# A change to a kernel

A Trainium2 kernel in raw Bass. Each change is traced through the code before it is run; then its result is given, and at the end why.

## The inputs

From the reference program:

~~~python
D_MODEL = 1024
BATCH = 1
SEQ = 2048
DEPTH = 1
DEC_BATCH = 8
DEC_SEQ = 1
PAST_LEN = 8192
PAGE_SIZE = 128
MIX_WIDTH = D_MODEL
ATT_WIDTH = MIX_WIDTH // 2
SSM_WIDTH = MIX_WIDTH - ATT_WIDTH
HEAD_DIM = 64
N_ATT_HEADS = ATT_WIDTH // HEAD_DIM
SSM_GROUP_CH = 16
N_SSM_GROUPS = SSM_WIDTH // SSM_GROUP_CH
SSM_STATE = 64
IN_WIDTH = 3 * ATT_WIDTH + SSM_WIDTH
D_FF = 2816
CONV_W = 3
Q_BLOCK = 128
RMS_EPS = 1e-6
DT_MIN = 1e-3
DT_MAX = 1e-1
SB_BIAS_INIT = -6.0
kernel_name = "hymba_stickbreak_s5_convffn_step"
~~~

The reference program's inputs, by name, type and shape:

~~~text
x_prompt: float32 [1, 2048, 1024]
x_sample: float32 [8, 1, 1024]
cache_k: float32 [1, 640, 128, 8, 64]
cache_v: float32 [1, 640, 128, 8, 64]
state_ssm_re: float32 [1, 8, 32, 64]
state_ssm_im: float32 [1, 8, 32, 64]
state_ffn_conv: float32 [1, 8, 2, 2816]
page_table: int32 [8, 64]
g_pre_mix: float32 [1, 1024]
w_in: float32 [1, 1024, 2048]
sb_bias: float32 [1, 8]
g_att_out: float32 [1, 512]
lam_re: float32 [1, 32, 64]
lam_im: float32 [1, 32, 64]
log_dt: float32 [1, 32]
b_re: float32 [1, 32, 64, 16]
b_im: float32 [1, 32, 64, 16]
c_re: float32 [1, 32, 16, 64]
c_im: float32 [1, 32, 16, 64]
d_skip: float32 [1, 32, 16]
w_glu: float32 [1, 512, 512]
g_ssm_out: float32 [1, 512]
w_out: float32 [1, 1024, 1024]
g_post_mix: float32 [1, 1024]
g_pre_ffn: float32 [1, 1024]
w_gate: float32 [1, 1024, 2816]
w_up: float32 [1, 1024, 2816]
conv_w: float32 [1, 3, 2816]
conv_b: float32 [1, 2816]
w_down: float32 [1, 2816, 1024]
g_post_ffn: float32 [1, 1024]
~~~

## The kernel

This version passes the check below. Parts that the changes do not touch are left out, as marked.

~~~python
import math
from contextlib import ExitStack
import concourse.bass as bass
from concourse import mybir
F32 = mybir.dt.float32
F32R = mybir.dt.float32r
I32 = mybir.dt.int32
ALU = mybir.AluOpType
ACT = mybir.ActivationFunctionType
AX = mybir.AxisListType
P = 128
D = 1024
KD = D // P
T = 2048
NS = 8
NT = T + NS
H, HD = 8, 64
AW = H * HD
QT = AW // P
G, GC, NP = 32, 16, 64
PAIRS = G // 2
L = 8
NC = T // L
FF = 2816
FT = FF // P
PAGE = 128
NPG = 64
# ... lines 28 to 33 stand in the diff
GELU_SET = 11
class Stage:
    def __init__(self, nc, ctx, name):
        self.nc, self.ctx, self.name, self.signals = nc, ctx, name, []
        ctx.callback(self.end)
    def end(self):
        if self.signals:
            self.nc.clear_and_free_semaphores(self.signals)
            self.nc.all_engine_barrier()
    def sb(self, name, shape, dt=F32):
        return self.ctx.enter_context(self.nc.sbuf_tensor(f"{self.name}_{name}", shape, dt))
    def far(self, name, shape, dt=F32):
        return self.ctx.enter_context(self.nc.sbuf_tensor(f"{self.name}_{name}", shape, dt, side="right"))
    def ps(self, name, shape):
        return self.ctx.enter_context(self.nc.psum_tensor(f"{self.name}_{name}", shape, F32))
    def sem(self, name):
        self.signals.append(self.nc.alloc_semaphore(name=f"{self.name}_{name}"))
        return self.signals[-1]
    def sems(self, name, n):
        return [self.sem(f"{name}{i}") for i in range(n)]
# ... lines 54 to 57 left out
def stage_project(nc, A, keep, later):
    with ExitStack() as outer:
        mo = Stage(nc, outer, "project")
        xh, xl = mo.sb("xh", [P, KD, NT], F32R), mo.sb("xl", [P, KD, NT], F32R)
# ... lines 62 to 65 left out
def project_qku(nc, A, keep, xh, xl):
    with ExitStack() as ctx:
        m = Stage(nc, ctx, "qku")
        XS = 4
# ... lines 70 to 79 left out
        wh, wl = ({x: m.sb(f"w{x}{part}", [P, KD, P], F32R) for x in "qku"} for part in ("h", "l"))
        qu_sb = m.sb("qu_sb", [P, NT])
        bank = m.ps("bank", [P, 8, CH])
        s_rows = m.sb("s_rows", [P, 2, P])
        ident, mhalf, eps, sel = keep["ident"], keep["mhalf"], keep["eps"], keep["sel"]
        x_loaded = m.sems("x_loaded", XS)
        g_loaded = m.sem("g_loaded")
        squared, rms_steps, rms_ready = m.sem("squared"), m.sem("rms_steps"), m.sem("rms_ready")
        normed, turned, gained, x_hi, x_lo = (m.sem(n) for n in ("normed", "turned", "gained", "x_hi", "x_lo"))
        w_hi, w_lo = ({x: m.sem(f"w{x}_{part}") for x in "qku"} for part in ("hi", "lo"))
        w_loaded = {x: m.sem(f"w{x}_loaded") for x in "qku"}
# ... lines 91 to 94 left out
        consts, waited = m.sem("consts"), m.sem("waited")
# ... lines 96 to 102 left out
        K_BANK, T_BANK, S_BANK = 2, 4, 7
# ... lines 104 to 115 left out
                def load_x(t):
                    s, n, _ = place(t)
                    if t >= XS:
                        sp.wait_ge(turned, t - XS + 1)
                    src = x_p[t] if t < LASTX else A["x_sample"].rearrange("b o d -> (b o) d")
                    sp.dma_start(xt[0:n, s, :], src).then_inc(x_loaded[s], 16)
# ... lines 122 to 177 left out
                def split(x, i):
                    act.wait_ge(w_loaded[x], i * 16 + 16)
                    act.activation(wh[x][:], w[x][:], ACT.Copy).then_inc(w_hi[x], 1)
# ... lines 181 to 274 left out
                def split(x, i):
                    dve.wait_ge(w_hi[x], i + 1)
                    dve.tensor_tensor(wl[x][:], w[x][:], wh[x][:].bitcast(F32), ALU.subtract).then_inc(w_lo[x], 1)
# ... lines 278 to 441 left out
    return dict(m=m, raw=raw, c_raw=c_raw, ldt=ldt, b_raw=b_raw, cT=cT, dT=dT, lam=lam, sm=sm, e_base=e_base, ang=ang, cnt=cnt, sc=sc, rho8=rho8, pw=pw, pwd=pwd, bb=bb, CL=CL, tmp=tmp, turn_by=turn_by)
# ... lines 443 to 448 left out
        v_bank = m.ps("bank", [P, 4, AW])
        bank = m.ps("bank_pre", [P, 3, CH])
        ident = keep["ident"]
# ... lines 452 to 454 left out
        w_loaded, w_hi, w_lo = m.sems("w_loaded", KD), m.sem("w_hi"), m.sem("w_lo")
# ... lines 456 to 653 left out
        ident = keep["ident"]
# ... lines 655 to 665 left out
        BL = flat_rot.rearrange("p (r a q) -> p r a q", r=2, a=PAIRS)
# ... lines 667 to 675 left out
        bank = m.ps("bank2", [P, 8, CH])
# ... lines 677 to 683 left out
        s_ready, s_read, h_ready, y_ready, z_ready = (m.sem(n) for n in ("s_ready", "s_read", "h_ready", "y_ready", "z_ready"))
# ... lines 685 to 955 left out
PP = 2
# ... lines 957 to 963 left out
def stage_attention(nc, A, keep):
# ... lines 965 to 975 left out
    with ExitStack() as ctx:
        m = Stage(nc, ctx, "att")
        ident = keep["ident"]
        NX, NW, NZ = 4, 4, 5
# ... lines 980 to 1008 left out
        bank = m.ps("bank3", [P, 8, CH])
        O_B, S_B = NZ, 7
        row_loaded, waited = m.sem("row_loaded"), m.sem("waited")
# ... lines 1012 to 1035 left out
        QUAD = P // VG
# ... lines 1037 to 1064 left out
        with nc.Block() as block:
# ... lines 1066 to 1191 left out
                def split(b, c):
                    i = NCH - 1 - c
                    cs = slice(c * CH, (c + 1) * CH)
                    act.wait_ge(qk_loaded[i], 64 * (b + 1))
                    if not (isinstance(b, int) and b == 0):
                        act.wait_ge(z_ready, (b - 1) * NU + LAST[c] + 1)
                    act.activation(qhh[:, cs], qf[:, i, :], ACT.Copy).then_inc(qk_hi, 1)
                    act.activation(khl[:, cs], kf[:, i, :], ACT.Copy).then_inc(qk_hi, 1)
                    act.activation(kh1[0:HD, cs], kf[0:HD, i, :], ACT.Copy).then_inc(qk_hi, 1)
                    if c == NCH - 1:
                        act.wait_ge(wide_set, 2)
                        act.wait_ge(bias_now_ready, b + 1)
                    act.activation(qlb[HD:P, cs], wide[HD:P, :], ACT.Copy, scale=bias_now[HD:P, :]).then_inc(b_filled, 1)
# ... lines 1205 to 1294 left out
                def split(b, c):
                    i = NCH - 1 - c
                    cs, low = slice(c * CH, (c + 1) * CH), slice(HD, P)
                    dve.wait_ge(qk_hi, b * 3 * NCH + 3 * i + 3)
                    tt(qlb[0:HD, cs], qf[0:HD, i, :], qhh[0:HD, cs].bitcast(F32), ALU.subtract).then_inc(qk_lo, 1)
                    tt(khl[low, cs], kf[low, i, :], khl[low, cs].bitcast(F32), ALU.subtract).then_inc(qk_lo, 1)
# ... lines 1301 to 1377 left out
            def _(pe):
# ... lines 1379 to 1471 left out
                rounds(pe, round_)
                pe.wait_ge(logw_s, NS)
# ... lines 1474 to 1484 stand in the diff
            m = Stage(nc, ctx, "glu")
# ... lines 1486 to 1488 left out
            wo = m.sb("wo", [P, 2, D])
            wg, wgh, wgl = m.sb("wg", [P, QT, AW]), m.sb("wgh", [P, QT, AW], F32R), m.sb("wgl", [P, QT, AW], F32R)
            half = m.sb("half", [P, 2, CH])
            z_loaded, wg_loaded, wo_loaded = m.sems("z_loaded", NCH + 1), m.sems("wg_loaded", QT), m.sems("wo_loaded", 2)
            z0_loaded, z0_hi, z0_lo = m.sems("z0_loaded", QT), m.sem("z0_hi"), m.sem("z0_lo")
# ... lines 1494 to 1496 left out
            glu_ready, gate_ready, ss_ready = (m.sem(n) for n in ("glu_ready", "gate_ready", "ss_ready"))
            def chunk(tc):
                return (tc * CH, CH) if tc < NCH else (T, NS)
            with nc.Block() as block:
# ... lines 1501 to 1575 left out
                def _(dve):
# ... lines 1577 to 1587 left out
                    for tc in range(NCH + 1):
# ... lines 1589 to 1591 left out
                        for co in range(QT):
# ... lines 1593 to 1597 left out
                            dve.wait_ge(gate_ready, i + 1)
                            if tc < NCH:
                                t = o // NC
                                out = ssT[:, co, 0:T].rearrange("p (k t) -> p t k", t=L)[:, t:t + 2, :]
                                sig, z = (x.rearrange("p (t k) -> p t k", t=2) for x in (half[:, i % 2, :], zT[:, co, o:o + n]))
                            else:
                                out, sig, z = ssT[:, co, T:NT], half[:, i % 2, 0:n], zT[:, co, o:o + n]
                            dve.tensor_tensor(out, sig, z, ALU.mult).then_inc(ss_ready, 1)
                            if tc < NCH and co % 2 == 1:
                                k = i // 2
                                dve.wait_ge(wo_hi, k + 1)
# ... lines 1609 to 1617 stand in the diff
            sq = m.sb("sq", [P, KD, P])
            xr, y = m.sb("xr", [P, 2, D]), m.sb("y", [P, 2, D])
            junk = m.sb("junk", [P, D])
            xn = m.sb("xn", [P, D])
# ... lines 1622 to 1624 left out
            g_loaded, mix_loaded, x_loaded = m.sem("g_loaded"), m.sems("mix_loaded", 2), m.sems("x_loaded", 2)
            squared, sums_ready, sums_copied = m.sem("squared"), m.sem("sums_ready"), m.sem("sums_copied")
# ... lines 1627 to 1629 left out
            mix_hi, mix_lo, mixed, half_y = m.sem("mix_hi"), m.sem("mix_lo"), m.sem("mixed"), m.sem("half_y")
            y_ready, y_squared, y_scaled = m.sem("y_ready"), m.sem("y_squared"), m.sem("y_scaled")
            x1_ready, x1_squared, xn_ready, turned = m.sem("x1_ready"), m.sem("x1_squared"), m.sem("xn_ready"), m.sem("turned")
            xt_ready = m.sem("xt_ready")
            waited = m.sem("waited")
            x1_stored, xt_stored, one_set = m.sems("x1_stored", 2), m.sems("xt_stored", 2), m.sem("one_set")
            def rows(t):
                return NS if isinstance(t, int) and t == NTL - 1 else P
# ... lines 1638 to 1655 stand in the diff
                            sp.wait_ge(mixed, (t - 1) * 2)
                            sp.nop().then_inc(waited, 1)
                        for j, x in enumerate(("attT", "ssT")):
# ... lines 1659 to 1663 left out
                        sp.dma_start(xr[0:n, s, :], x).then_inc(x_loaded[s], 16)
                    def store_xt(t, s):
                        n = rows(t)
                        sp.wait_ge(xt_ready, t + 1)
                        sp.nop().then_inc(waited, 1)
                        sp.dma_start(A["xnT"].rearrange("(k p) n -> p k n", p=P)[:, :, bass.ds(t * P, n)], xt[:, s, :, 0:n]
                                     ).then_inc(xt_stored[s], 16)
                    load(0, 0)
                    load(1, 1)
# ... lines 1673 to 1680 stand in the diff
                        sp.nop().then_inc(waited, 1)
                        sp.dma_start(A["x1"][bass.ds(t * P, n), :], y[0:n, s, :]).then_inc(x1_stored[s], 16)
# ... lines 1683 to 1688 stand in the diff
                        sp.wait_ge(xt_stored[s], 16 * (NTL // 2 + 1 - s))
                @block.gpsimd
                def _(pool):
                    pool.memset(one[:], 1.0).then_inc(one_set, 1)
                    def norm(t, s, ready, summed, out, mean, width, done):
                        n = rows(t)
# ... lines 1695 to 1718 left out
                def _(act):
                    def prepare(t, s):
                        n = rows(t)
                        act.wait_ge(mix_loaded[s], 16 * (t + 2 - s))
                        if at_least(t, 1):
                            act.wait_ge(sums_ready, t)
                        act.activation(sq[:, :, 0:n], mix[:, s, :, 0:n], ACT.Square, scale=AW ** -0.5).then_inc(squared, 1)
# ... lines 1726 to 1736 stand in the diff
                            act.wait_ge(x1_stored[s], 8 * (t - s))
                        for j in range(2):
                            act.activation(y[0:n, s, j * CH:(j + 1) * CH], bank[0:n, j, :], ACT.Copy, scale=st[0:n, s, 2:3]
                                           ).then_inc(half_y, 1)
                        act.wait_ge(y_ready, t * 2 + 2)
# ... lines 1742 to 1751 left out
                def _(dve):
                    stt, tt = dve.scalar_tensor_tensor, dve.tensor_tensor
                    def prepare(t, s):
# ... lines 1755 to 1759 left out
                        tt(mixl[:, s, :, 0:n], mix[:, s, :, 0:n], mixh[:, s, :, 0:n].bitcast(F32), ALU.subtract).then_inc(mix_lo, 1)
                    def copy_sums(t, s):
                        n = rows(t)
                        dve.wait_ge(sums_ready, t + 1)
                        tt(st[0:n, s, 0:2], bank[0:n, 7, 0:2], one[0:n, :].to_broadcast([n, 2]), ALU.mult).then_inc(sums_copied, 1)
                    def gain(t, s):
                        n = rows(t)
                        dve.wait_ge(turned, t + 1)
                        if at_least(t, 2):
# ... lines 1769 to 1774 stand in the diff
                    copy_sums(0, 0)
                    def tile(t, s):
# ... lines 1777 to 1782 stand in the diff
                            dve.wait_ge(half_y, t * 2 + j + 1)
                            stt(y[0:n, s, c], bank[0:n, 2 + j, :], st[0:n, s, 3:4], y[0:n, s, c], ALU.mult, ALU.add).then_inc(y_ready, 1)
                        if before(t, NTL - 1):
                            copy_sums(t + 1, 1 - s)
                        dve.wait_ge(ry_ready, t + 1)
                        dve.wait_ge(y_ready, t * 2 + 2)
                        stt(y[0:n, s, :], y[0:n, s, :], st[0:n, s, 5:6], gpost[0:n, :], ALU.mult, ALU.mult).then_inc(y_scaled, 1)
                        dve.wait_ge(y_scaled, t + 1)
                        dve.wait_ge(x_loaded[s], 8 * (t + 2 - s))
                        tt(y[0:n, s, :], y[0:n, s, :], xr[0:n, s, :], ALU.add).then_inc(x1_ready, 1)
                        if at_least(t, 1):
                            gain(t - 1, 1 - s)
                        dve.wait_ge(rx_ready, t + 1)
# ... lines 1796 to 1801 stand in the diff
                        n = rows(t)
                        pe.wait_ge(folded, t + 1)
# ... lines 1804 to 1818 left out
                    def tile(t, s):
                        n = rows(t)
                        pe.wait_ge(mix_lo, t + 1)
                        for j in range(2):
                            if at_least(t, 1):
                                pe.wait_ge(y_ready if j else half_y, t * 2)
                            for c in range(2):
                                for k in range(j * QT, (j + 1) * QT):
                                    for q, (x, w) in enumerate(((mixh, woh), (mixh, wol), (mixl, woh))):
# ... lines 1828 to 1830 left out
                            if j == 0 and isinstance(t, int) and t == 0:
                                sums(t)
                        if before(t, NTL - 1):
# ... lines 1834 to 1857 stand in the diff
        xs = m.sb("xs", [P, KD, QUAD])
        gbuf = m.sb("gbuf", [P, 2, CW - 1 + CH])
# ... lines 1860 to 1888 stand in the diff
        s_saved, s_tapped, s_gelu, s_h = m.sem("s_saved"), m.sem("s_tapped"), m.sem("s_gelu"), m.sem("s_h")
        sd_loaded, sd_used, sd_upper, sd_summed, sd_placed = (
            m.sems("sd_loaded", 2), m.sem("sd_used"), m.sem("sd_upper"), m.sem("sd_summed"), m.sem("sd_placed"))
        s_squared, s_mean, s_r, s_scaled, s_y, s_x1, s_stored = (
            m.sem(n) for n in ("s_squared", "s_mean", "s_r", "s_scaled", "s_y", "s_x1", "s_stored"))
        down_ready, squared, mean_ready, r_ready = (m.sem(n) for n in ("down_ready", "squared", "mean_ready", "r_ready"))
        scaled, y_ready, x1_loaded, y_stored = (m.sems(n, TB) for n in ("scaled", "y_ready", "x1_loaded", "y_stored"))
        tails_turned, tails_copied, conv_stored = m.sem("tails_turned"), m.sem("tails_copied"), m.sem("conv_stored")
        waited = m.sem("waited")
        X_AT = 4
        NTG = (FT + GRP - 1) // GRP
        def blocks(eng, body):
            with eng.Fori(0, BL - 1) as b:
                body(b, False)
            body(LASTB, True)
        def channel_tiles(eng, b, body, unrolled):
# ... lines 1905 to 1908 left out
            with eng.Fori(0, FT // 2 - 1) as i:
# ... lines 1910 to 1913 left out
        def sample_tiles(f):
            return () if f == 0 else (0, 1) if f == 1 else (f,)
# ... lines 1916 to 1922 stand in the diff
                w_v = [A[x][0].rearrange("(k p) c -> p k c", p=P) for x in ("w_gate", "w_up")]
                def weights(j, f):
                    sp.dma_start(wf[:, j], w_v[j][:, :, bass.ds(f * P, P)]).then_inc(w_loaded[j], 16)
                def down_rows(b, f):
                    sp.wait_ge(wd_lo, b * FT + max(f - 1, 0))
                    if f < 2:
                        sp.nop().then_inc(waited, 1)
                        sp.wait_ge(x_lo, KD)
                        sp.wait_ge(y_stored[2 + f], 16 * b)
                        sp.nop().then_inc(waited, 1)
                    sp.dma_start(wdf[:, f % 2, :], A["w_down"][0, f * P:(f + 1) * P, :]).then_inc(wd_loaded[f % 2], 16)
                def sample_down_rows(f):
                    if f == 0:
                        sp.wait_ge(wd_lo, LASTB * FT)
                        for t in (2, 3):
                            sp.wait_ge(y_stored[t], 16 * LASTB)
                    elif f < FT - 2:
                        sp.wait_ge(sd_used, f)
                    else:
                        sp.wait_ge(s_made, FT)
                        for j in range(2):
                            sp.wait_ge(w_lo[j], BL * FT)
                    for p in range(2):
# ... lines 1946 to 1979 stand in the diff
                        sp.wait_ge(y_stored[0], 16 * LASTB)
                        for j in range(2):
                            sp.dma_start(w0_s[j], w_v[j][:, :, 0:P]).then_inc(w0_loaded, 16)
# ... lines 1983 to 2031 left out
            def _(pool):
# ... lines 2033 to 2053 left out
                def one_block(b, last):
                    if last:
                        norm_samples()
                    for t in range(TB):
                        norm(b, t)
                    pool.wait_ge(scaled[1], b + 1)
                    pool.wait_ge(x1_loaded[1], 16 * (b + 1))
                    pool.tensor_tensor(x1[1], fy[1], x1[1], ALU.add).then_inc(y_ready[1], 1)
# ... lines 2062 to 2072 stand in the diff
                        if f < 2:
                            pe.wait_ge(scaled[j], b)
                        else:
                            pe.wait_ge(used, b * FT + f - 1)
                        for k in range(KD):
                            if f == 0 and j == 0:
                                pe.wait_ge(x_lo, b * KD + k + 1)
                            for n, (w, x) in enumerate(((wh, xh), (wh, xl), (wl, xh))):
                                mm = pe.matmul(bank[:, first + f % 2, :], w[:, j, k, :], x[:, k, :],
                                               start=(k == 0 and n == 0), stop=(k == KD - 1 and n == 2))
                        mm.then_inc(done, 1)
                    def sample_channels(f):
# ... lines 2085 to 2093 left out
                        for j in range(2) if f == 0 else (None,):
                            cols = slice(0, 2 * P) if j is None else slice(j * P, (j + 1) * P)
                            for k in range(KD):
                                q = k % GRP
                                mm = pe.matmul(bank[q * QUAD:(q + 1) * QUAD, S_B + f % 2, cols], xs[:, k, :],
# ... lines 2099 to 2101 left out
                    def turn_samples(f):
                        pe.wait_ge(s_copied, f + 1)
                        for q in range(2):
                            mm = pe.matmul(bank[:, S_B + f % 2, S_G + q * NS:S_G + (q + 1) * NS], s_rows[:, f % 2, q, :],
                                           sel[:], start=True, stop=True, skip_group_check=True)
                        mm.then_inc(s_ready, 1)
                    def sample_down(f):
# ... lines 2109 to 2114 left out
                        for p in range(2):
                            w = wdf[:, p, :] if f < FT - 2 else stage[:, p * D:(p + 1) * D]
                            for c in range(2):
                                q = 2 * p + c
                                mm = pe.matmul(bank[q * QUAD:(q + 1) * QUAD, SD_B, :], hs[:, f + p, :], w[:, c * CH:(c + 1) * CH],
                                               start=(f == 0), stop=(f == FT - 2), skip_group_check=True)
                        mm.then_inc(sd_used, 2)
                    def turn_tails(c):
# ... lines 2123 to 2129 left out
                        for f in range(GRP * c, end):
                            mm = pe.transpose(bank[0:CW - 1 + NS, TL_B, (f % GRP) * P:(f % GRP + 1) * P], tails[:, f, :], ident[:])
                        mm.then_inc(tails_turned, 1)
                    for f in range(FT):
# ... lines 2134 to 2143 stand in the diff
                            turn_tails(f // GRP - 1)
                    for f in range(FT):
# ... lines 2146 to 2151 left out
                        for t in order:
# ... lines 2153 to 2168 left out
                            for n, (x, w) in enumerate(((hh, wdh), (hh, wdl), (hl, wdh))):
                                for c in range(2):
                                    mm = pe.matmul(bank[:, 2 * t + c, :], x[:, f, cols], w[:, sl, c * CH:(c + 1) * CH],
                                                   start=(f == 0 and n == 0), stop=(f == FT - 1 and n == 2))
                            if f == FT - 1:
# ... lines 2174 to 2184 stand in the diff
                def split_down(b, f):
                    act.wait_ge(wd_loaded[f % 2], wd_count(b, f))
# ... lines 2187 to 2193 stand in the diff
                    n = P * (min(GRP * (c + 1), FT) - GRP * c)
                    if c == 0:
                        for t in range(2):
                            act.wait_ge(y_stored[t], 16 * LASTB)
                        act.wait_ge(y_ready[3], LASTB)
                    act.wait_ge(tails_turned, c + 1)
                    act.activation(last_gates[:, c * GRP * P:c * GRP * P + n], bank[0:CW - 1 + NS, TL_B, 0:n], ACT.Copy
                                   ).then_inc(tails_copied, 1)
                def one_block(b, last):
# ... lines 2203 to 2239 left out
                    for f in range(2, FT):
# ... lines 2241 to 2243 left out
                        if f == X_AT and last:
# ... lines 2245 to 2248 left out
                            act.activation(xf[0:NS], y_s, ACT.Square, scale=D ** -0.5, accum_out=st[0:NS, TB, 0:1]).then_inc(s_squared, 1)
                            act.wait_ge(s_squared, 1)
                    for t in range(TB):
                        act.wait_ge(down_ready, b * TB + t + 1)
                        if not last:
                            act.wait_ge(x_lo, (b + 2) * KD)
                        act.wait_ge(squared, b * TB + t)
                        act.wait_ge(mean_ready, b * TB)
                        act.activation(xf[:], bank[:, 2 * t:2 * t + 2, :], ACT.Square, scale=D ** -0.5,
# ... lines 2258 to 2267 stand in the diff
                ts, tt, stt = dve.tensor_scalar, dve.tensor_tensor, dve.scalar_tensor_tensor
                def split(j, n):
                    dve.wait_ge(w_hi[j], n + 1)
                    tt(wl[:, j], wf[:, j], wh[:, j].bitcast(F32), ALU.subtract).then_inc(w_lo[j], 1)
                def split_down(b, f):
# ... lines 2273 to 2288 stand in the diff
                def one_block(b, last):
                    def taps(f, s, g, end):
                        at = bass.ds(f + s, 1)
                        one = lambda x: x[:, at].rearrange("p o n -> p (o n)")
                        p = one(prm)
                        tap = lambda k: p[:, TAP + k:TAP + k + 1]
                        gb, c = gbuf[:, s, :], conv[:, s, :]
                        dve.wait_ge(saved, g)
                        dve.wait_ge(tapped, g * CW)
                        ts(gb[:, 0:CW - 1], one(tails)[:, 0:CW - 1], 1.0, None, ALU.mult).then_inc(carried, 1)
# ... lines 2299 to 2374 left out
def hybrid_layer(nc, A):
    for name, shape in (("qT", [AW, NT]), ("kT", [AW, NT]), ("uT", [AW, NT]), ("zT", [AW, NT]), ("attT", [AW, NT]),
                        ("ssT", [AW, NT]), ("x1", [NT, D]), ("xnT", [D, NT])):
        A[name] = nc.dram_tensor(name + "_dram", shape, F32).ap()
    with ExitStack() as ctx:
        m = Stage(nc, ctx, "kept")
        keep = dict(ident=m.sb("ident", [P, P]), mhalf=m.sb("mhalf", [P, 1]), eps=m.sb("eps", [P, 1]), sel=m.sb("sel", [P, NS]))
        with ExitStack() as later:
# ... lines 2383 to 2390 stand in the diff
_OUTS = (("y_prompt", (1, T, D)), ("y_sample", (NS, 1, D)),
         ("k_prompt", (1, 1, T, H, HD)), ("v_prompt", (1, 1, T, H, HD)),
# ... lines 2393 to 2395 left out
         ("conv_prompt", (1, 1, 2, FF)), ("conv_sample", (1, NS, 2, FF)))
# ... lines 2397 to 2401 left out
    arrays, A = {}, {}
# ... lines 2403 to 2405 left out
        A[name] = nc.dram_tensor(f"in_{name}_dram", a.shape, mybir.dt.from_np(a.dtype), kind="ExternalInput").ap()
    for name, shape in _OUTS:
        A[name] = nc.dram_tensor(f"out_{name}_dram", shape, F32, kind="ExternalOutput").ap()
# ... lines 2409 to 2411 left out
~~~

## The check

Each version is built for the chip and then run in the instruction-level simulator with its race detector on. The run must end, and the outputs must be finite and agree with the reference within bounds. A version can fail by a data race, a semaphore race, a deadlock, NaN or inf, wrong values, a read of memory that it has not written, or a refusal by the build. The simulator fills memory that was never written with NaN and refuses most reads of bytes that still belong to an earlier tile. The race detector takes semaphore waits and drains, with what follows from them, as order. Queue order serves between TensorE's matmuls and transposes, except in the row-tile case below; on another engine it does not order a compute instruction's write after an earlier compute instruction's read, whatever the distance. It also counts as data races, when nothing orders them, two engines on one PSUM bank and 32-partition quadrant, reads included; two matmuls from different row tiles of one tiling mode into one bank and quadrant; and two Pool instructions in which different Q7 cores both read or both write the same 16 partitions, the cores being counted from each operand's start partition. A wait on an engine's compute instruction covers its earlier compute instructions. Most reads of SBUF or PSUM bytes last written under another tensor's name are refused, padding included.

## Change 1, to the kernel above

~~~diff
--- before.py
+++ after.py
@@ -28,6 +28,9 @@
 CH = 512
 GRP = 4
 QUAD = P // GRP
+CW = 3
+ROWS = NS * (CW - 1) + CW + 1
+TAP, BIAS = NS * (CW - 1), ROWS - 1
 NCH = T // CH
 EPS = 1e-6
 EXP_LN_SET = 6
@@ -1474,11 +1477,26 @@
                 for n in range(NKK):
                     samples_v(NS - 1, n, True)
                 finish_sequence(NS - 1)
-def stage_mix(nc, A, keep):
+def ffn_ahead(nc, ctx, bank):
+    m = Stage(nc, ctx, "ahead")
+    stage = m.far("stage", [P, 2 * KD * P + 2 * CH])
+    wdf = m.far("wdf", [P, 2, D])
+    wf = stage[:, 0:2 * KD * P].rearrange("p (j k c) -> p j k c", j=2, k=KD)
+    xf = stage[:, 2 * KD * P:].rearrange("p (z n) -> p z n", z=2)
+    x_slot = (xf[:, 0, :], xf[:, 1, :], wdf[:, 0, 0:CH], wdf[:, 1, 0:CH])
+    xh, xl = m.far("xh", [P, KD, CH], F32R), m.far("xl", [P, KD, CH], F32R)
+    wh, wl = m.far("wh", [P, 2, KD, P], F32R), m.far("wl", [P, 2, KD, P], F32R)
+    prm = m.far("prm", [P, FT, ROWS])
+    x_loaded, w_loaded = m.sems("x_loaded", 4), m.sems("w_loaded", 2)
+    x_hi, x_lo, w_hi, w_lo = m.sem("x_hi"), m.sem("x_lo"), m.sems("w_hi", 2), m.sems("w_lo", 2)
+    gate_ready, up_ready = m.sem("gate_ready"), m.sem("up_ready")
+    return dict(bank=bank, prm=prm, stage=stage, wdf=wdf, wf=wf, xf=xf, x_slot=x_slot, xh=xh, xl=xl, wh=wh, wl=wl, x_loaded=x_loaded,
+                w_loaded=w_loaded, x_hi=x_hi, x_lo=x_lo, w_hi=w_hi, w_lo=w_lo, gate_ready=gate_ready, up_ready=up_ready)
+def stage_mix(nc, A, keep, ahead):
+    bank = Stage(nc, ahead, "tail").ps("bank", [P, 8, CH])
     with ExitStack() as outer:
         mo = Stage(nc, outer, "mix")
         ident, mhalf, eps = keep["ident"], keep["mhalf"], keep["eps"]
-        bank = mo.ps("bank", [P, 8, CH])
         woh, wol = mo.sb("woh", [P, KD, D], F32R), mo.sb("wol", [P, KD, D], F32R)
         gm = mo.sb("gm", [P, KD])
         with ExitStack() as ctx:
@@ -1609,9 +1627,21 @@
                                 dve.tensor_tensor(wol[:, k, :], wo[:, k % 2, :], woh[:, k, :].bitcast(F32), ALU.subtract).then_inc(wo_lo, 1)
                             i += 1
                     dve.wait_ge(wo_lo, KD)
+        early = ffn_ahead(nc, ahead, bank)
         with ExitStack() as ctx:
             m = Stage(nc, ctx, "norm")
             NTL = T // P + 1
+            wf, x_slot, f_xh, f_xl, f_wh, f_wl, f_x_loaded, f_w_loaded, f_x_hi, f_x_lo, f_w_hi, f_w_lo, gate_ready, up_ready = (
+                early[x] for x in ("wf", "x_slot", "xh", "xl", "wh", "wl", "x_loaded", "w_loaded", "x_hi", "x_lo", "w_hi", "w_lo",
+                                   "gate_ready", "up_ready"))
+            rowbuf = m.sb("rowbuf", [P, 2, D])
+            rows_loaded, rows_turned, prm_ready = m.sems("rows_loaded", 2), m.sem("rows_turned"), m.sem("prm_ready")
+            prm = early["prm"]
+            NPC = 3
+            pieces = [(n * D, min(D, FF - n * D)) for n in range(NPC)]
+            row_tiles = [o // P for o, _ in pieces] + [FT]
+            W_AT = NTL - 3
+            X_HALF = KD // 2
             gpre, gpost = m.sb("gpre", [P, KD]), m.sb("gpost", [P, D])
             mix = m.sb("mix", [P, 2, KD, P])
             mixh, mixl = m.sb("mixh", [P, 2, KD, P], F32R), m.sb("mixl", [P, 2, KD, P], F32R)
@@ -1638,18 +1668,27 @@
             def tiles(eng, body):
                 for t in range(2):
                     body(t, t)
-                with eng.Fori(1, T // P // 2 - 1) as i:
+                with eng.Fori(1, T // P // 2 - 2) as i:
                     for s in range(2):
                         body(i * 2 + s, s)
-                for t in range(NTL - 3, NTL):
+                for t in range(NTL - 5, NTL):
                     body(t, t % 2)
             def at_least(t, n):
                 return not isinstance(t, int) or t >= n
             def before(t, n):
                 return not isinstance(t, int) or t < n
+            def now(t, n):
+                return isinstance(t, int) and t == n
             with nc.Block() as block:
                 @block.sync
                 def _(sp):
+                    w_v = [A[x][0].rearrange("(k p) c -> p k c", p=P) for x in ("w_gate", "w_up")]
+                    def ffn_weights(j, f):
+                        sp.dma_start(wf[:, j], w_v[j][:, :, f * P:(f + 1) * P]).then_inc(f_w_loaded[j], 16)
+                    def ffn_x(k):
+                        if k >= X_HALF:
+                            sp.wait_ge(f_x_lo, k - X_HALF + 1)
+                        sp.dma_start(x_slot[k % 4], A["xnT"][k * P:(k + 1) * P, 0:CH]).then_inc(f_x_loaded[k % 4], 16)
                     def load(t, s):
                         n = rows(t)
                         if at_least(t, 2):
@@ -1673,8 +1712,29 @@
                     with nc.allow_non_contiguous_dma(reason="a gain per partition"):
                         sp.dma_start(gpre[:], A["g_pre_ffn"].rearrange("o (k p) -> p (o k)", p=P)).then_inc(g_loaded, 16)
                     sp.dma_start(gpost[:], A["g_post_mix"].to_broadcast([P, D])).then_inc(g_loaded, 16)
+                    def load_rows(n):
+                        o, c = pieces[n]
+                        for r, x in ((0, A["state_ffn_conv"][0].rearrange("b w f -> (b w) f")), (TAP, A["conv_w"][0]), (BIAS, A["conv_b"])):
+                            sp.dma_start(rowbuf[r:r + x.shape[0], n % 2, 0:c], x[:, o:o + c]).then_inc(rows_loaded[n % 2], 16)
+                    for n in range(2):
+                        load_rows(n)
+                    for j in range(2):
+                        ffn_weights(j, 0)
                     def tile(t, s):
                         n = rows(t)
+                        if now(t, W_AT - 1):
+                            sp.wait_ge(rows_turned, row_tiles[1])
+                            load_rows(2)
+                            for slot in range(2):
+                                sp.wait_ge(xt_stored[slot], 16 * 2)
+                            for k in range(X_HALF):
+                                ffn_x(k)
+                        if now(t, W_AT):
+                            for k in range(X_HALF, KD):
+                                ffn_x(k)
+                        if now(t, W_AT + 1):
+                            sp.wait_ge(f_w_lo[0], 1)
+                            ffn_weights(0, 1)
                         if before(t, NTL - 2):
                             load(t + 2, s)
                         sp.wait_ge(x1_ready, t + 1)
@@ -1683,6 +1743,8 @@
                         if at_least(t, 1):
                             store_xt(t - 1, 1 - s)
                     tiles(sp, tile)
+                    sp.wait_ge(f_w_lo[1], 1)
+                    ffn_weights(1, 1)
                     store_xt(NTL - 1, 0)
                     for s in range(2):
                         sp.wait_ge(x1_stored[s], 16 * (NTL // 2 + 1 - s))
@@ -1726,11 +1788,25 @@
                         if at_least(t, 2):
                             act.wait_ge(mixed, (t - 1) * 2)
                         act.activation(mixh[:, s, :, 0:n], mix[:, s, :, 0:n], ACT.Copy).then_inc(mix_hi, 1)
+                    def ffn_split_w(j):
+                        act.wait_ge(f_w_loaded[j], 16)
+                        act.activation(f_wh[:, j], wf[:, j], ACT.Copy).then_inc(f_w_hi[j], 1)
+                    def ffn_split_x(k):
+                        act.wait_ge(f_x_loaded[k % 4], 16 * (k // 4 + 1))
+                        act.activation(f_xh[:, k, :], x_slot[k % 4], ACT.Copy).then_inc(f_x_hi, 1)
                     prepare(0, 0)
                     def tile(t, s):
                         n = rows(t)
                         if before(t, NTL - 1):
                             prepare(t + 1, 1 - s)
+                        if now(t, W_AT):
+                            ffn_split_w(0)
+                            for k in range(X_HALF):
+                                ffn_split_x(k)
+                        if now(t, W_AT + 1):
+                            for k in range(X_HALF, KD):
+                                ffn_split_x(k)
+                            ffn_split_w(1)
                         act.wait_ge(mixed, t * 2 + 1)
                         act.wait_ge(r_ready, t + 1)
                         if at_least(t, 2):
@@ -1769,6 +1845,12 @@
                             dve.wait_ge(xt_stored[s], 8 * (t - s))
                         tt(xt[:, s, :, 0:n], bank[:, 4:6, :].rearrange("p b (j t) -> p (b j) t", t=P)[:, :, 0:n],
                            gpre[:, :, None].to_broadcast([P, KD, n]), ALU.mult).then_inc(xt_ready, 1)
+                    def ffn_split_w(j):
+                        dve.wait_ge(f_w_hi[j], 1)
+                        tt(f_wl[:, j], wf[:, j], f_wh[:, j].bitcast(F32), ALU.subtract).then_inc(f_w_lo[j], 1)
+                    def ffn_split_x(k):
+                        dve.wait_ge(f_x_hi, k + 1)
+                        tt(f_xl[:, k, :], x_slot[k % 4], f_xh[:, k, :].bitcast(F32), ALU.subtract).then_inc(f_x_lo, 1)
                     prepare(0, 0)
                     dve.wait_ge(g_loaded, 32)
                     dve.wait_ge(one_set, 1)
@@ -1777,6 +1859,16 @@
                         n = rows(t)
                         if before(t, NTL - 1):
                             prepare(t + 1, 1 - s)
+                        if now(t, W_AT):
+                            ffn_split_w(0)
+                            for k in range(X_HALF):
+                                ffn_split_x(k)
+                        if now(t, W_AT + 1):
+                            for k in range(X_HALF, KD):
+                                ffn_split_x(k)
+                            ffn_split_w(1)
+                            dve.wait_ge(rows_turned, FT)
+                            dve.tensor_copy(prm[:], bank[:, 6, 0:FT * ROWS].rearrange("p (f r) -> p f r", r=ROWS)).then_inc(prm_ready, 1)
                         dve.wait_ge(mixed, t * 2 + 2)
                         for j in range(2):
                             c = slice(j * CH, (j + 1) * CH)
@@ -1796,6 +1888,7 @@
                         dve.tensor_scalar(xn[0:n, :], y[0:n, s, :], st[0:n, s, 7:8], None, ALU.mult).then_inc(xn_ready, 1)
                     tiles(dve, tile)
                     gain(NTL - 1, 0)
+                    dve.wait_ge(prm_ready, 1)
                 @block.tensor
                 def _(pe):
                     def sums(t):
@@ -1834,24 +1927,40 @@
                             sums(t + 1)
                         if at_least(t, 1):
                             turn(t - 1)
+                        for n in range(NPC):
+                            if now(t, NTL - 5 + n):
+                                turn_rows(n)
+                    def turn_rows(n):
+                        pe.wait_ge(rows_loaded[n % 2], 48 * (n // 2 + 1))
+                        for f in range(row_tiles[n], row_tiles[n + 1]):
+                            o = (f - row_tiles[n]) * P
+                            pe.transpose(bank[:, 6, f * ROWS:(f + 1) * ROWS], rowbuf[0:ROWS, n % 2, o:o + P], ident[0:ROWS, 0:ROWS]
+                                         ).then_inc(rows_turned, 1)
+                    def ffn_first(j, done):
+                        pe.wait_ge(f_w_lo[j], 1)
+                        for k in range(KD):
+                            pe.wait_ge(f_x_lo, k + 1)
+                            for n, (w, x) in enumerate(((f_wh, f_xh), (f_wh, f_xl), (f_wl, f_xh))):
+                                mm = pe.matmul(bank[:, 2 * j, :], w[:, j, k, :], x[:, k, :], start=(k == 0 and n == 0), stop=(k == KD - 1 and n == 2))
+                        mm.then_inc(done, 1)
                     tiles(pe, tile)
+                    pe.wait_ge(half_y, NTL * 2)
+                    ffn_first(0, gate_ready)
                     turn(NTL - 1)
-def stage_ffn(nc, A, keep):
+                    pe.wait_ge(y_ready, NTL * 2)
+                    ffn_first(1, up_ready)
+    return early
+def stage_ffn(nc, A, keep, early):
     with ExitStack() as ctx:
         m = Stage(nc, ctx, "ffn")
         ident, mhalf, eps, sel = keep["ident"], keep["mhalf"], keep["eps"], keep["sel"]
         BL = NCH
         TB = CH // P
-        CW = 3
-        ROWS = NS * (CW - 1) + CW + 1
-        TAP, BIAS = NS * (CW - 1), ROWS - 1
         LASTB = BL - 1
-        stage = m.sb("stage", [P, 2 * KD * P + 2 * CH])
-        wf = stage[:, 0:2 * KD * P].rearrange("p (j k c) -> p j k c", j=2, k=KD)
-        xf = stage[:, 2 * KD * P:].rearrange("p (z n) -> p z n", z=2)
-        xh, xl = m.sb("xh", [P, KD, CH], F32R), m.sb("xl", [P, KD, CH], F32R)
-        wh, wl = m.sb("wh", [P, 2, KD, P], F32R), m.sb("wl", [P, 2, KD, P], F32R)
-        wdf = m.sb("wdf", [P, 2, D])
+        bank, prm, stage, wdf, wf, xf, x_slot, xh, xl, wh, wl = (
+            early[x] for x in ("bank", "prm", "stage", "wdf", "wf", "xf", "x_slot", "xh", "xl", "wh", "wl"))
+        x_loaded, w_loaded, x_hi, x_lo, w_hi, w_lo, gate_ready, up_ready = (
+            early[x] for x in ("x_loaded", "w_loaded", "x_hi", "x_lo", "w_hi", "w_lo", "gate_ready", "up_ready"))
         wdh, wdl = m.sb("wdh", [P, 2, D], F32R), m.sb("wdl", [P, 2, D], F32R)
         hh, hl = m.sb("hh", [P, FT, CH], F32R), m.sb("hl", [P, FT, CH], F32R)
         hs = m.sb("hs", [P, FT, QUAD])
@@ -1860,29 +1969,22 @@
         conv = m.sb("conv", [P, 2, CH])
         s_rows = m.sb("s_rows", [P, 2, 2, P])
         small = m.sb("small", [P, 2, NS])
-        prm = m.sb("prm", [P, FT, ROWS])
         tails = m.sb("tails", [P, FT, CW - 1 + NS])
         sums = m.sb("sums", [P, 3, D])
         gpost = m.sb("gpost", [P, D])
         st = m.sb("st", [P, TB + 1, 2])
-        bank = m.ps("bank", [P, 8, CH])
         G_B, U_B, SD_B, TL_B, S_B = 0, 2, 4, 5, 6
         S_G, S_U = 2 * P, 2 * P + NS
         x1 = (sums[:, 0, :], sums[:, 1, :], wdf[:, 0, :], wdf[:, 1, :])
         fy = (sums[:, 2, :], conv[:].rearrange("p c n -> p (c n)"), sums[:, 2, :], sums[:, 2, :])
-        x_slot = (xf[:, 0, :], xf[:, 1, :], wdf[:, 0, 0:CH], wdf[:, 1, 0:CH])
-        rows = sums[0:ROWS].rearrange("p k n -> p (k n)")[:, 0:FF]
         last_gates = sums[0:CW - 1 + NS].rearrange("p k n -> p (k n)")[:, 0:FF]
         y_s = gbuf[0:NS, :, CW - 1:]
         x1_s = stage[0:NS, 0:D]
         w0_s = [x.rearrange("p (k c) -> p k c", k=KD) for x in (stage[:, 2 * KD * P:], sums[:, 0, :])]
-        rows_loaded, g_loaded, w0_loaded = m.sem("rows_loaded"), m.sem("g_loaded"), m.sem("w0_loaded")
+        g_loaded, w0_loaded = m.sem("g_loaded"), m.sem("w0_loaded")
         tails_zeroed, hs_zeroed, xs_zeroed, xs_loaded = (m.sem(n) for n in ("tails_zeroed", "hs_zeroed", "xs_zeroed", "xs_loaded"))
-        rows_turned, prm_ready = m.sem("rows_turned"), m.sem("prm_ready")
-        x_loaded, w_loaded, wd_loaded = m.sems("x_loaded", 4), m.sems("w_loaded", 2), m.sems("wd_loaded", 2)
-        x_hi, x_lo, w_hi, w_lo = m.sem("x_hi"), m.sem("x_lo"), m.sems("w_hi", 2), m.sems("w_lo", 2)
+        wd_loaded = m.sems("wd_loaded", 2)
         wd_hi, wd_lo, wd_used = m.sem("wd_hi"), m.sem("wd_lo"), m.sem("wd_used")
-        gate_ready, up_ready = m.sem("gate_ready"), m.sem("up_ready")
         gate_copied, carried, saved = m.sem("gate_copied"), m.sem("carried"), m.sem("saved")
         tapped, gelu_ready, h_ready, hh_ready, hl_ready = (m.sem(n) for n in ("tapped", "gelu_ready", "h_ready", "hh_ready", "hl_ready"))
         s_made, s_copied, s_ready = m.sem("s_made"), m.sem("s_copied"), m.sem("s_ready")
@@ -1916,7 +2018,7 @@
         def wd_count(b, f):
             return 16 * (b * (FT // 2) + f // 2 + 1)
         def x_count(b, k):
-            return 16 * (k // 4 + 1) if isinstance(b, int) and b == 0 else 16 * ((b - 1) * (KD // 2) + 2 + k // 2 + 1)
+            return 16 * ((b - 1) * (KD // 2) + 2 + k // 2 + 1)
         with nc.Block() as block:
             @block.sync
             def _(sp):
@@ -1946,34 +2048,20 @@
                         slot = wdf[:, p, :] if f < FT - 2 else stage[:, p * D:(p + 1) * D]
                         sp.dma_start(slot, A["w_down"][0, (f + p) * P:(f + p + 1) * P, :]).then_inc(sd_loaded[p], 16)
                 def load_x(b, k):
-                    if isinstance(b, int) and b == 0:
-                        if k >= 4:
-                            sp.wait_ge(x_lo, k - 3)
-                        slot = k % 4
-                    else:
-                        sp.wait_ge(x_lo, b * KD + max(k - 1, 0))
+                    sp.wait_ge(x_lo, b * KD + max(k - 1, 0))
+                    sp.nop().then_inc(waited, 1)
+                    if k < 2:
+                        sp.wait_ge(squared, (b - 1) * TB)
                         sp.nop().then_inc(waited, 1)
-                        if k < 2:
-                            sp.wait_ge(squared, (b - 1) * TB)
-                            sp.nop().then_inc(waited, 1)
-                        slot = k % 2
+                    slot = k % 2
                     sp.dma_start(x_slot[slot], A["xnT"][k * P:(k + 1) * P, bass.ds(b * CH, CH)]).then_inc(x_loaded[slot], 16)
                 def load_x1(b, t):
                     if t < 2:
-                        sp.wait_ge(prm_ready, 1)
                         sp.wait_ge(y_stored[t], 16 * b)
                     else:
                         sp.wait_ge(wd_lo, (b + 1) * FT + t - 3)
                     sp.nop().then_inc(waited, 1)
                     sp.dma_start(x1[t], A["x1"][bass.ds(b * CH + t * P, P), :]).then_inc(x1_loaded[t], 16)
-                weights(0, 0)
-                for k in range(KD):
-                    load_x(0, k)
-                    if k == 3:
-                        weights(1, 0)
-                for j in range(2):
-                    sp.wait_ge(w_lo[j], 1)
-                    weights(j, 1)
                 def one_block(b, last):
                     if last:
                         sp.wait_ge(squared, LASTB * TB)
@@ -2062,11 +2150,7 @@
                 blocks(pool, one_block)
             @block.tensor
             def _(pe):
-                pe.wait_ge(rows_loaded, 48)
-                for f in range(FT):
-                    pe.transpose(bank[:, S_B, f * ROWS:(f + 1) * ROWS], rows[:, f * P:(f + 1) * P], ident[0:ROWS, 0:ROWS]
-                                 ).then_inc(rows_turned, 1)
-                def one_block(b, last):
+                def one_block(b, last, begun=False):
                     def channels(j, f):
                         first, used, done = ((G_B, gate_copied, gate_ready), (U_B, h_ready, up_ready))[j]
                         pe.wait_ge(w_lo[j], b * FT + f + 1)
@@ -2134,10 +2218,12 @@
                         tiles = sample_tiles(f) if last else ()
                         for x in tiles:
                             sample_channels(x)
-                        channels(0, f)
+                        if not (begun and f == 0):
+                            channels(0, f)
                         for x in tiles:
                             turn_samples(x)
-                        channels(1, f)
+                        if not (begun and f == 0):
+                            channels(1, f)
                         if last and f % 2 == 0 and f:
                             sample_down(f - 2)
                         if last and f % GRP == 0 and f:
@@ -2174,11 +2260,12 @@
                                 mm.then_inc(down_ready, 1)
                             if t == order[-1]:
                                 pe.nop().then_inc(wd_used, 1) if f == FT - 1 else mm.then_inc(wd_used, 1)
-                blocks(pe, one_block)
+                one_block(0, False, True)
+                with pe.Fori(1, BL - 1) as b:
+                    one_block(b, False)
+                one_block(LASTB, True)
             @block.scalar
             def _(act):
-                for r, x in ((0, A["state_ffn_conv"][0].rearrange("b w f -> (b w) f")), (TAP, A["conv_w"][0]), (BIAS, A["conv_b"])):
-                    act.dma_start(rows[r:r + x.shape[0], :], x).then_inc(rows_loaded, 16)
                 def split(j, n):
                     act.wait_ge(w_loaded[j], n * 16 + 16)
                     act.activation(wh[:, j], wf[:, j], ACT.Copy).then_inc(w_hi[j], 1)
@@ -2187,7 +2274,7 @@
                     act.wait_ge(wd_used, b * FT + max(f - 1, 0))
                     act.activation(wdh[:, f % 2, :], wdf[:, f % 2, :], ACT.Copy).then_inc(wd_hi, 1)
                 def split_x(b, k):
-                    slot = k % 4 if isinstance(b, int) and b == 0 else k % 2
+                    slot = k % 2
                     act.wait_ge(x_loaded[slot], x_count(b, k))
                     act.activation(xh[:, k, :], x_slot[slot], ACT.Copy).then_inc(x_hi, 1)
                 def copy_tails(c):
@@ -2258,10 +2345,6 @@
                                        accum_out=st[:, t, 0:1]).then_inc(squared, 1)
                 act.add_instruction(mybir.InstLoadActFuncSet(name=nc.get_next_instruction_name(),
                                                              act_func_set_id=GELU_SET, ins=[], outs=[]))
-                split(0, 0)
-                for k in range(KD):
-                    split_x(0, k)
-                split(1, 0)
                 blocks(act, one_block)
             @block.vector
             def _(dve):
@@ -2273,16 +2356,9 @@
                     dve.wait_ge(wd_hi, b * FT + f + 1)
                     tt(wdl[:, f % 2, :], wdf[:, f % 2, :], wdh[:, f % 2, :].bitcast(F32), ALU.subtract).then_inc(wd_lo, 1)
                 def split_x(b, k):
-                    slot = k % 4 if isinstance(b, int) and b == 0 else k % 2
+                    slot = k % 2
                     dve.wait_ge(x_hi, b * KD + k + 1)
                     tt(xl[:, k, :], x_slot[slot], xh[:, k, :].bitcast(F32), ALU.subtract).then_inc(x_lo, 1)
-                split(0, 0)
-                for k in range(KD):
-                    split_x(0, k)
-                split(1, 0)
-                dve.wait_ge(rows_turned, FT)
-                dve.tensor_copy(prm[:], bank[:, S_B, 0:FT * ROWS].rearrange("p (f r) -> p f r", r=ROWS)).then_inc(prm_ready, 1)
-                dve.wait_ge(prm_ready, 1)
                 dve.wait_ge(tails_zeroed, 1)
                 dve.wait_ge(hs_zeroed, 1)
                 dve.wait_ge(g_loaded, 16)
@@ -2383,8 +2459,8 @@
             pre = stage_project(nc, A, keep, later)
             stage_ssm(nc, A, keep, pre)
         stage_attention(nc, A, keep)
-        stage_mix(nc, A, keep)
-        stage_ffn(nc, A, keep)
+        with ExitStack() as ahead:
+            stage_ffn(nc, A, keep, stage_mix(nc, A, keep, ahead))
 _INS = ("x_prompt", "x_sample", "cache_k", "cache_v", "state_ssm_re", "state_ssm_im", "state_ffn_conv", "page_table",
         "g_pre_mix", "w_in", "sb_bias", "g_att_out", "lam_re", "lam_im", "log_dt", "b_re", "b_im", "c_re", "c_im", "d_skip",
         "w_glu", "g_ssm_out", "w_out", "g_post_mix", "g_pre_ffn", "w_gate", "w_up", "conv_w", "conv_b", "w_down", "g_post_ffn")
~~~

### Trace

1. The hunks in order.
 - Module constants: `CW=3`, `ROWS=8*2+3+1=20`, `TAP=16`, `BIAS=19`.
 - `ffn_ahead`: right-side `stage`, `wdf`, `xh`/`xl`, `wh`/`wl`, `prm`, and the x, w, gate and up semaphores. `bank` moves to stage "tail".
 - Norm setup: `rowbuf`, `rows_loaded`, `rows_turned`, `prm_ready`, `pieces`, `row_tiles`, `W_AT=14`, `X_HALF=4`.
 - `tiles`: the dynamic loop shrinks and the static tail becomes 12..16.
 - SP: row and weight loads before the tiles, row, weight and x loads in tiles 13, 14, 15 and a weight load at the end. ACT/DVE: splits in tiles 14 and 15. DVE copies `prm` from bank 6. PE: `turn_rows` in bank 6, `ffn_first` in banks 0 and 2.
 - `stage_ffn`: allocations, first loads, first splits and row transposes are removed, `x_count` and slots are simplified, PE block 0 is peeled. The caller gains `ahead`.

2. Loop bounds. The old `Fori(1, 7)` followed by 14..16 shows an exclusive end (tiles 2..13). The new `Fori(1, 6)` gives i=1..5, tiles 2..11, followed by `range(12, 17)`. All 17 tiles run once, and slot parity `t % 2` holds. In PE's FFN loop, 0, `Fori(1, 3)` = 1, 2, then 3 covers four blocks.

3. Space during norm, in bytes.
 - `ahead`: `stage` 3072*4=12288, `wdf` 8192, `xh`+`xl` 32768, `wh`+`wl` 16384, `prm` 22*20*4=1760; total 71392.
 - Mix: `woh`+`wol` 65536, `gm` 32.
 - Norm, printed: `rowbuf` 8192, `gpre` 32, `gpost` 4096, `mix` 8192, `mixh`+`mixl` 16384, `sq` 4096, `xr`+`y` 16384, `junk` 4096, `xn` 4096; total 65568.
 - `xt` as indexed, [P,2,KD,P], is 8192; `st` and `one` are about 100. `keep` is about 600.
 - The sum is about 211420 against 208 KiB = 212992, which the Trainium skill's SBUF page gives as approximately usable. About 1.5 KiB remains. The allocation lines 1622-1624 are left out, so this margin is not exact; no printed line exceeds it. In the FFN stage the same tensors only change side.

4. Lifetimes. `ffn_ahead` runs after the glu stack has closed. `ctx.callback(self.end)` is pushed before glu's tensors and therefore runs last, with its barrier, so no glu access remains. The right side unwinds only with `ahead`, after `stage_ffn`. The FFN semaphores belong to "ahead", so norm's `end` does not clear them, and `weights(j, 1)` may still be in flight across the boundary: ACT's `split` waits `w_loaded[j]` at 32 for n=1.

5. Rows. The pieces are 1024, 1024 and 768 columns, `row_tiles` = 0, 8, 16, 22. Each piece adds 3*16=48. PE waits 48 on slot 0, 48 on slot 1, then 96 on slot 0. Could `load_rows(2)` overwrite unread rows? SP waits `rows_turned` 8 in tile 13, which is all of piece 0's transposes. All 20 partitions that PE reads are loaded: 0..15, 16..18, 19. The largest column in bank 6 is 440, below 512.

6. Bank 6 in norm: the printed users are 0..1 (ACT), 2..3 (DVE), 4:6 (turn), 7 (sums). DVE's copy waits `rows_turned` 22, after which PE writes no row into bank 6. No collision arises. The destination `prm` is SBUF and the source is PSUM on DVE, which is legal.

7. The x loads. Block 0 needs xnT columns 0..511, that is tiles 0..3: two stores per slot, so `xt_stored[slot]` at 32. Could a later store's engine increments fill that count? `gain` waits `xt_stored[s]` at `8*(t-s)` before reusing `xt`, so store 4 is issued only after store 2 has fully landed. The count is unambiguous. Later stores touch columns from 1536 upward by then.
 Chunk 4 reuses slot 0 after `f_x_lo` 1; that DVE read follows ACT's `f_x_hi` 1. Both readers are covered. Chunk 7 waits 4 for slot 3.

8. Deadlock around tile 13. SP waits `rows_turned` 8, from PE's tile 12; that tile needs mix rows 12 and 13, loaded by SP in tiles 10 and 11. SP then issues chunks 0..3 and `load(15)`. `load(15)` waits `mixed` 28, PE's tile 13, which uses nothing later from SP.

9. Tile 14. SP first waits `f_x_lo` 1..4 before `load(16)`. DVE produces them after `prepare(15)`, needing ACT's `f_w_hi[0]` and `f_x_hi`. ACT's `prepare(15)` needs `load(15)`, already issued in SP tile 13. ACT's tile 13 needs `x1_stored[1]` 8*12=96, six stores up to tile 11; DVE's tile 13 needs tile 13's residual, loaded in SP tile 11. No cycle closes.
 PE's tile 14 needs `rows_loaded[0]` 96, issued in SP tile 13. ACT's `prepare(16)` in tile 15 needs `load(16)`, which follows the chunk loads.

10. Tile 15. SP waits `f_w_lo[0]` 1, reached in DVE tile 14, then overwrites `wf[:, 0]`; ACT's read precedes `f_w_hi`, hence `f_w_lo`. DVE handles chunks 4..7, `wl[:,1]`, then waits 22, which PE reached at the end of its tile 14. SP's last `f_w_lo[1]` wait is also met in DVE tile 15.

11. `ffn_first`. Is bank 0 free? `half_y` at 34 means ACT read banks 0 and 1 for all 17 tiles. Bank 2 is free at `y_ready` 34, two increments per tile from DVE. Between them `turn(16)` uses banks 4 and 5 and needs `xn_ready` 17, independent of the FFN work. `start` falls on the first of 24 matmuls in each bank, and no other group opens in banks 0 or 2, so the partial sums survive into FFN. The two results match `G_B + 0` and `U_B + 0`.

12. FFN, removed waits. `sp.wait_ge(prm_ready, 1)` in `load_x1` guarded `sums`, then aliased by `rows`; `rows` no longer lives there. DVE's `prm_ready` wait is now at the end of norm, and the barrier orders other readers. Left-out lines naming `prm_ready` or `rows` cannot be seen.

13. FFN counts. After norm `x_lo`=8, both `w_lo`=1, `x_loaded`=32 in every slot, `gate_ready`=`up_ready`=1. Block 1, k=0 gives `x_count` = 16*(0+2+0+1)=48 on slot 0: right. `channels(j, 1)` waits `w_lo[j]` 2 and `scaled[j]` 0: consistent. Skipping only f=0 leaves block 1 waiting `x_lo` 9..16 as before.

14. The peeled block passes an integer b=0, making `scaled[j]` waits literally 0; a threshold of zero is met at once. PE's `n` reused in `tile` is assigned after the last use of `rows(t)`, so nothing is clobbered. `w_loaded` 32 cannot be confused with 16, since the second load follows `w_lo`.

15. Forecast: a pass. The riskiest new access is PE writing bank 0 while norm still finishes; `pe.wait_ge(half_y, NTL * 2)` closes it. What remains is the narrow SBUF margin of step 3 with its unseen lines, a build refusal if it went wrong.

Verdict before the run: it passes the check (chance of passing: 83 in 100).

### Result

The version passed the check. It also gave the right result on a Trainium2 chip.

## Why change 1 passed

A near version deadlocked:

~~~text
DeadlockException: Deadlock detected!
simulate(): machine quiescent with 7 timeline(s) still parked — deadlock:
  Core 0: DVE waits for PE, PE waits for DVE.
  The program has branches, so an instruction said to be still to come may never run.
  Core 0: DVE is stuck at I-21075 (TensorCopy, kernel.py:2349): ffn_rows_turned (Sem121) is 0 and must be >= 22. PE I-14625 (Matmult, kernel.py:2133) would add 1, but comes 25 instructions after I-14599, where PE is stuck; 21 more instructions would add to it.
[cut]
~~~

From that version to this one (the hunks that bear on the fault; 9 others are left out):

~~~diff
--- before.py
+++ after.py
@@ -1703,4 +1713,10 @@
                         sp.dma_start(gpre[:], A["g_pre_ffn"].rearrange("o (k p) -> p (o k)", p=P)).then_inc(g_loaded, 16)
                     sp.dma_start(gpost[:], A["g_post_mix"].to_broadcast([P, D])).then_inc(g_loaded, 16)
+                    def load_rows(n):
+                        o, c = pieces[n]
+                        for r, x in ((0, A["state_ffn_conv"][0].rearrange("b w f -> (b w) f")), (TAP, A["conv_w"][0]), (BIAS, A["conv_b"])):
+                            sp.dma_start(rowbuf[r:r + x.shape[0], n % 2, 0:c], x[:, o:o + c]).then_inc(rows_loaded[n % 2], 16)
+                    for n in range(2):
+                        load_rows(n)
                     for j in range(2):
                         ffn_weights(j, 0)
@@ -1708,4 +1724,6 @@
                         n = rows(t)
                         if now(t, W_AT - 1):
+                            sp.wait_ge(rows_turned, row_tiles[1])
+                            load_rows(2)
                             for slot in range(2):
                                 sp.wait_ge(xt_stored[slot], 16 * 2)
@@ -1850,4 +1868,6 @@
                                 ffn_split_x(k)
                             ffn_split_w(1)
+                            dve.wait_ge(rows_turned, FT)
+                            dve.tensor_copy(prm[:], bank[:, 6, 0:FT * ROWS].rearrange("p (f r) -> p f r", r=ROWS)).then_inc(prm_ready, 1)
                         dve.wait_ge(mixed, t * 2 + 2)
                         for j in range(2):
@@ -1907,4 +1928,13 @@
                         if at_least(t, 1):
                             turn(t - 1)
+                        for n in range(NPC):
+                            if now(t, NTL - 5 + n):
+                                turn_rows(n)
+                    def turn_rows(n):
+                        pe.wait_ge(rows_loaded[n % 2], 48 * (n // 2 + 1))
+                        for f in range(row_tiles[n], row_tiles[n + 1]):
+                            o = (f - row_tiles[n]) * P
+                            pe.transpose(bank[:, 6, f * ROWS:(f + 1) * ROWS], rowbuf[0:ROWS, n % 2, o:o + P], ident[0:ROWS, 0:ROWS]
+                                         ).then_inc(rows_turned, 1)
                     def ffn_first(j, done):
                         pe.wait_ge(f_w_lo[j], 1)
@@ -2128,9 +2151,4 @@
             @block.tensor
             def _(pe):
-                def turn_rows():
-                    pe.wait_ge(rows_loaded, 48)
-                    for f in range(FT):
-                        pe.transpose(bank[:, S_B, f * ROWS:(f + 1) * ROWS], rows[:, f * P:(f + 1) * P], ident[0:ROWS, 0:ROWS]
-                                     ).then_inc(rows_turned, 1)
                 def one_block(b, last, begun=False):
                     def channels(j, f):
@@ -2203,6 +2221,4 @@
                         if not (begun and f == 0):
                             channels(0, f)
-                        if begun and f == 1:
-                            turn_rows()
                         for x in tiles:
                             turn_samples(x)
@@ -2346,7 +2360,4 @@
                     dve.wait_ge(x_hi, b * KD + k + 1)
                     tt(xl[:, k, :], x_slot[slot], xh[:, k, :].bitcast(F32), ALU.subtract).then_inc(x_lo, 1)
-                dve.wait_ge(rows_turned, FT)
-                dve.tensor_copy(prm[:], bank[:, S_B, 0:FT * ROWS].rearrange("p (f r) -> p f r", r=ROWS)).then_inc(prm_ready, 1)
-                dve.wait_ge(prm_ready, 1)
                 dve.wait_ge(tails_zeroed, 1)
                 dve.wait_ge(hs_zeroed, 1)
~~~

The easiest place to break is DVE's wait for the row transposes, since PE and DVE depend on each other.

In the near version DVE ran `dve.wait_ge(rows_turned, FT)` ahead of its FFN blocks, while PE ran `turn_rows()` only after `channels(0, 1)` of block 0. The message shows `ffn_rows_turned` at 0 against 22, with PE stuck 25 instructions before the first transpose. `channels(0, 1)` issues 24 matmuls and first waits `w_lo[0]` at 2. The message has PE waiting for DVE, and that wait fits: norm left the count at 1, and in the printed code only DVE's split adds to it, while the `scaled[0]` wait beside it asks for 0. The message does not name PE's semaphore, and DVE's next split stands in left-out lines.

Here PE runs `turn_rows` for its three pieces in norm tiles 12, 13 and 14, and DVE waits 22 in tile 15. The printed waits of PE's tile 14 need nothing from DVE behind that wait: `mix_lo` 15 and `y_ready` 28 come from DVE's tiles 13 and earlier. The waits inside `turn`, and those inside `sums` but for the one on `folded`, are left out, and the pass shows that they close no cycle. The third piece is issued by SP in tile 13 after `rows_turned` 8, met by PE's tile 12. So the cycle is gone. The rule comes from the code: a wait must not stand, in queue order, ahead of the work that its producer needs.

The trace in hindsight. Steps 9 and 10 decided it: PE's tile 14 needs rows that SP issues in tile 13, and DVE's wait in tile 15 follows. Step 5 supports them with 8, 16, 22 transposes and waits of 48, 48, 96.



Step 3 estimated about 211420 bytes with some allocations left out; the result settles that the build finds room. Step 11 rested on a left-out line for `turn(16)` and its `xn_ready` count, and step 12 left open unseen uses of `rows` or `prm_ready`; the pass leaves neither as a fault in this run. The closing step ranked PE's bank 0 write as riskiest, while the near run failed over the place of the transposes.

To carry over. When first-iteration work moves to an earlier stage and leaves a one-time wait behind, check on both queues that nothing the producer must pass first is made by the waiting engine after that wait.
